# A change to a kernel

A Trainium2 kernel in raw Bass. Each change is traced through the code before it is run; then its result is given, and at the end why.

## The inputs

From the reference program:

~~~python
D_MODEL = 1024
BATCH = 1
SEQ = 512
DEPTH = 2
CHUNK = 64
Q_BLOCK = 128
N_MEM = 256
N_A_LAYERS = DEPTH // 2
N_B_LAYERS = DEPTH - N_A_LAYERS
EPS = 1e-6
M_HEADS = 4
M_HEAD_DIM = D_MODEL // M_HEADS
M_WIDTH = M_HEADS * M_HEAD_DIM
CONV_W = 4
B_HEADS = 8
QK_NOPE = 128
QK_ROPE = 64
QK_HEAD = QK_NOPE + QK_ROPE
V_HEAD = 128
B_WIDTH = B_HEADS * V_HEAD
Q_LORA = 384
KV_LORA = 256
ROPE_THETA = 10000.0
MEM_HEADS = 4
MEM_HEAD_DIM = 128
MEM_WIDTH = MEM_HEADS * MEM_HEAD_DIM
A_IN = 2 * M_WIDTH + 3 * M_WIDTH + 2 * M_HEADS + 2 * MEM_WIDTH
B_IN = Q_LORA + B_WIDTH + 2 * MEM_WIDTH
A_MIX = M_WIDTH + MEM_WIDTH
B_MIX = B_WIDTH + MEM_WIDTH
DEPTH_2 = 1
MEM_LEN = 256
POOL_WIDTH = D_MODEL // 2
POOL_WINDOWS = (2, 4, 8, 16)
POOL_GROUPS = len(POOL_WINDOWS)
POOL_GROUP_WIDTH = POOL_WIDTH // POOL_GROUPS
DIFF_HEADS = 4
DIFF_HEAD_DIM = 64
DIFF_V_DIM = 2 * DIFF_HEAD_DIM
Q_WIDTH = DIFF_HEADS * 2 * DIFF_HEAD_DIM
ATTN_WIDTH = DIFF_HEADS * DIFF_V_DIM
CROSS_HEADS = 4
def setup_inputs(seed=0):
    out = dict(first_inputs(seed))
    for name, value in second_inputs(seed + 1).items():
        if name != "x":
            out[name + "_2"] = value
    return out
def setup_inputs(seed=0):
    import zlib
    import numpy as np
    out = dict(_drawn_inputs(seed))
    spreads = {}
    factors = {'a_norm': 5.148,
     'a_conv_b': 25.289,
     'a_ig_bias': 64.0,
     'a_h_norm': 8.0,
     'b_norm': 8.0,
     'b_q_lat_norm': 8.0,
     'b_q_gain': 8.0,
     'kv_norm': 8.0,
     'kv_lat_norm': 8.0,
     'k_gain': 8.0,
     'mem_norm': 8.0,
     'mem_q_gain': 8.0,
     'mem_k_gain': 8.0,
     'g_mix_2': 17.025,
     'pool_scale_2': 48.376,
     'lambda_q1_2': 4.271,
     'lambda_k1_2': 3.102,
     'lambda_k2_2': 8.001,
     'g_subln_2': 200.0,
     'g_cross_2': 174.184,
     'g_mem_2': 64.0,
     'g_mlp_2': 26.744,
     'g_final_2': 22.599}
    for name, (base, spread) in spreads.items():
        noise = np.random.default_rng([zlib.crc32(name.encode()), seed]).standard_normal(out[name].shape)
        drawn = base * np.exp(spread * noise) if base else spread * noise
        out[name] = jnp.asarray(drawn.astype(out[name].dtype))
    for name, factor in factors.items():
        out[name] = (out[name] * factor).astype(out[name].dtype)
    return out
~~~

## The kernel

This version passes the check below. Parts that the changes do not touch are left out, as marked.

~~~python
import concourse.bass as bass
import concourse.mybir as mybir
import math
import numpy as np
from collections import Counter, deque, namedtuple
from contextlib import ExitStack
F32 = mybir.dt.float32
F32R = mybir.dt.float32r
I32 = mybir.dt.int32
BF16 = mybir.dt.bfloat16
ALU = mybir.AluOpType
ACT = mybir.ActivationFunctionType
# ... lines 13 to 16 left out
TT = SEQ // P
# ... lines 18 to 26 left out
N_MEM = 256
MT = N_MEM // P
B_HEADS = 8
# ... lines 30 to 35 left out
DIFF_HEADS = 4
DIFF_DIM = 64
LAMBDA_INIT = 0.8 - 0.6 * 1.0
CROSS_DIM = 256
# ... lines 40 to 112 left out
    after = i[None, :] > i[:, None]
    before = i[None, :] < i[:, None]
# ... lines 115 to 120 left out
def product_table():
    t = {}
    def add(name, w, K, parts, form, src, ev, tokens=SEQ, order=None, k0=0):
# ... lines 124 to 127 left out
    A, B, C = ("a_w_in",), ("b_w_in",), ("w_in_2",)
# ... lines 129 to 166 left out
PRODUCTS = product_table()
SRC_LEAD = {"hA": 2, "hB": 2, "hC": 2, "hD": 2, "hE": 2, "hK": 2, "m2T": 2}
# ... lines 169 to 176 left out
    kind, i = step[0], step[-1]
    wide_f32, turn = 1.68, 109
    if kind in ("msc", "mtp"):
        return 430 if kind == "msc" else 2 * turn
    if kind in ("csc", "ctp"):
        return 860 if kind == "csc" else 2 * turn
    if kind in ("mval", "cval"):
# ... lines 184 to 188 left out
    if kind in ("atp", "dtp"):
# ... lines 190 to 200 left out
def source_step(src, k):
# ... lines 202 to 205 left out
    if src in ("yA", "yB", "yC"):
        return ("ysplit", src, k)
    if src == "oD":
        return ("cval", k // 2)
# ... lines 210 to 212 left out
EMPTIES = {"nsq": (1,), "nrow": (1,), "hnt": (1,), "gate0": (2,), "gateT": (2,), "msc": (1,), "mtp": (1,),
           "mval": (1,), "hsc": (1, 1), "hval": (2,), "hty": (2,), "lat": (2,), "prep0": (1,), "prep1": (1,),
           "prep3": (1,), "prep4": (1,), "prep5": (1,), "prep6": (1,), "asc": (1,), "atp": (1,), "aval": (1,),
# ... lines 216 to 223 stand in the diff
           "silu": ("sig", "silu"), "ysplit": ("y_hi", "y_lo"), "conv": ("conv",),
           "hrs": ("ms", "rstd", "scaled"), "kvl0": ("sums", "ms", "rstd"), "kvl1": ("scaled",),
           "qll0": ("sums", "ms", "rstd"), "qll1": ("scaled",), "prep0": ("sums",),
           "prep1": ("sums", "ms", "rstd"), "prep2": ("sums", "nk"), "prep3": ("sums", "ms", "rstd", "kp"),
           "prep5": ("qp",), "prep6": ("scales",), "rot": ("rot",), "gateG": ("gate_sig",), "dval": ("dsum",),
# ... lines 229 to 232 left out
RING = {"hsc": 0, "hval": 0, "hty": 0}
Place = namedtuple("Place", "bank turn before after")
LATER = {}
class Plan:
    def __init__(self):
        self.order, self.done = [], set()
        self.place, self.reach, self.counts = {}, {}, Counter()
        self.filled, self.emptied = [0] * 8, [0] * 8
        self.rings, self.ring_at = [(4, 5, 6), (7,)], [0, 0]
        self.lanes, self.soon = [deque(), deque()], deque()
        self.chunks, self.n_split, self.n_fetch = [], 0, 0
# ... lines 244 to 250 stand in the diff
        self.done.add(step)
        for i, (bank, empties) in enumerate(banks):
            self.filled[bank] += 1
            before = self.emptied[bank]
            self.emptied[bank] += empties
            self.place[step, i] = Place(bank, self.filled[bank], before, self.emptied[bank])
        for signal in SIGNALS.get(step[0], ()):
            self.counts[signal] += 1
            self.reach[signal, step] = self.counts[signal]
# ... lines 260 to 270 stand in the diff
        self.last[lane] = self.clock
        for step in self.lanes[lane].popleft()[1]:
            self.put_side(lane, step)
    def advance(self, lane):
        if self.lanes[lane]:
            after, steps, lag = self.lanes[lane][0]
            if all(a in self.done for a in after) and self.clock - self.last[lane] >= lag:
                self.take(lane)
    def step(self):
# ... lines 280 to 282 left out
        for lane in (1, 0):
            self.advance(lane)
    def force(self, step):
        if any(step in group for group in self.soon):
# ... lines 287 to 289 left out
        lane = next((n for n in (0, 1) if any(step in group[1] for group in self.lanes[n])), None)
        assert lane is not None, ("nothing to wait for", step)
# ... lines 292 to 297 left out
    def need(self, *steps):
        for step in steps:
            while step not in self.done:
                self.force(step)
    def product(self, name, before_ev=(), soon=None, into=(0, 1, 2, 3)):
        pr = PRODUCTS[name]
        ks, i = k_tiles(name), 0
        for c, (k0, kk) in enumerate(pr.order):
# ... lines 306 to 316 left out
            for inner in range(kk):
                ahead = ks[min(i + SRC_LEAD.get(pr.src, 0), len(ks) - 1)]
                self.need(source_step(pr.src, ks[i]), source_step(pr.src, ahead))
                banks = [(into[j], EV_EMPTIES[pr.ev]) for j in range(n_out(name))] if i == 0 else ()
# ... lines 321 to 342 left out
    def after_residual(self, name):
        norm, turn, first = NORM_AFTER[name[:-1]], TURN_AFTER.get(name[:-1]), 4 * int(name[-1])
# ... lines 345 to 358 left out
def order_of_work():
# ... lines 360 to 363 left out
    def scales(lane, norm, row=True, after=(), lag=4000):
        p.side(lane, after, lag=0)
        p.side(lane, (), ("nsq", norm), ("nsum", norm), lag=lag)
        if row:
            p.side(lane, (), ("ndiag", norm), lag=2600)
            p.side(lane, (), ("nrow", norm), lag=2600)
    def head_norm(lane, x, n_tiles, in_softmax):
        squares = [(("hnsq", x, i),) + ((("hnr", x),) if i == n_tiles - 1 else ()) for i in range(n_tiles)]
        turn = [(("hnt", x, h),) for h in range(MEM_HEADS)]
        if in_softmax:
            for steps in turn + squares + [(("hnscale", x),)]:
                p.side(lane, (), *steps)
        else:
            for steps in squares + [()]:
                p.side(lane, (), *steps)
            for i in range(0, n_tiles, 2):
# ... lines 380 to 402 stand in the diff
    p.n_fetch = 2
    p.put(("load_x", 2))
# ... lines 405 to 420 left out
    for n in range(4):
        p.soon.append([("turn", "memT", 2 * n), ("turn", "memT", 2 * n + 1)] + squares("mem", n))
    p.soon.append([("masks",)])
    scales(0, "a", after=[("sqp", "a", 7)], lag=0)
    p.product("mqA", [("nsum", "a")])
    p.ahead = SPLIT_SLOTS
    scales(0, "mem", row=False, after=[("sqp", "mem", 3)])
    p.product("mk0", [("nsum", "mem")], into=(5, 7))
    p.product("mv0", [("nsum", "mem")])
    p.put(("gate_loads",))
    head_norm(0, "mqA", TT, True)
    head_norm(1, "mk0", MT, False)
    for q in range(4):
        p.side(1, [("turn", "hA", 2 * q + 1)], (f"gate{q}",))
    p.side(1, [("nrow", "a")], ("gateP",))
    p.side(1, (), ("gateA",))
# ... lines 437 to 444 stand in the diff
            group = [("hsc", h, si)] if si < TT else []
            group += [("hval", h, si - 1)] if si > 0 else []
            p.side(1, after if si == 0 else (), *group, lag=5000)
        p.side(1, (), ("hrs", h))
        for c in range(2):
            p.side(1, (), ("hty", h, c), lag=2600 if c else 6500)
    for h in range(M_HEADS):
        mlstm_head(h)
    p.need(("hnt", "mk0", 3), ("nrow", "a"))
    p.put(("heads",))
    for h in range(M_HEADS):
        p.product(f"qkA{h}", (), lambda j: [(("conv", h, j),)] + ([(("csilu", h),)] if j == 3 else []))
        if h >= 1:
            p.need(("hsc", h - 1, 3))
        if h >= 2:
            p.need(("hval", h - 2, 3))
# ... lines 461 to 480 left out
    for step in (("qll0",), ("qll1",)):
        p.side(1, (), step, lag=1500)
    p.product("ckvB")
    for step in (("kvl0",), ("kvl1",)):
        p.side(1, (), step, lag=1500)
    p.product("mk1")
    head_norm(0, "mk1", MT, False)
    p.product("mqB")
    head_norm(0, "mqB", TT, True)
    p.product("mv1")
    for n in range(3):
        p.side(1, (), (f"rotab{n}",), lag=1000)
    for k in range(2):
        p.side(1, (), ("lat", "latT", k))
    for k in range(3):
# ... lines 496 to 522 stand in the diff
        if q == 3:
            p.need(("aval", 1))
        p.product(f"kvB{q}")
        p.need(("lat", "qlT", 2))
        p.product(f"quB{q}")
        for n in range(7):
            p.side(1, (), (f"prep{n}", q), lag=2600)
    def gated(name):
        p.product(name, (), lambda j: [(("silu", name, j),)])
    mem_b(0)
    mem_b(2)
    p.need(("nrow", "b"))
    gated("mzB0")
    gated("mzB1")
    p.need(("kpe",))
# ... lines 538 to 562 left out
    def rotate(x):
        for i in range(TT):
            p.side(0, (), ("rot", x, i))
        for h in range(4):
            p.side(0, (), ("rtp", x, h))
# ... lines 568 to 571 left out
    units = [(h, j) for h in range(DIFF_HEADS) for j in range(TT)]
    turned, closing = None, []
    for n in range(len(units) + 6):
        group, after = [], [("rtp", "q", 3)] if n == 0 else []
        for parts in closing:
            if parts:
                group += parts.pop(0)
        if turned is not None:
            group.append(("dval", *turned))
            if turned[1] == TT - 1:
                h = turned[0]
# ... lines 583 to 594 stand in the diff
    p.need(("rtp", "q", 3))
    for g in range(POOL_GROUPS):
        p.side(1, (), ("pw", g))
    for g in range(POOL_GROUPS):
        p.side(1, [("gateG", "gC0"), ("nrow", "m2")], ("pp", g), ("ysplit", "yC", g))
# ... lines 600 to 604 left out
    p.product("ckD0")
    p.product("ckD1")
    p.rings = [(4, 5), (6, 7)]
# ... lines 608 to 614 stand in the diff
    p.product("outD1")
    p.put(("enter", "outD1"))
    scales(0, "e", after=[("sqp", "e", 7)])
# ... lines 618 to 624 left out
    for kind in ("nsq", "nsum", "ndiag", "nrow"):
# ... lines 626 to 638 left out
        self.tensor, self.first, self.tokens = tensor, first, tokens
    def at(self, part, k):
        o = (k % 2) * self.tokens
        return self.tensor[:, part, self.first + k // 2, o:o + self.tokens]
# ... lines 643 to 647 left out
    def __init__(self, arena, at=0, end=ARENA):
        self.arena, self.at, self.end = arena, at, end
    def take(self, *shape):
        n = math.prod(shape)
        assert self.at + n <= self.end, f"arena {self.at + n} > {self.end}"
        a = self.arena[:, self.at:self.at + n]
        self.at += n
        if len(shape) == 2:
            return a.rearrange("p (a b) -> p a b", a=shape[0])
        if len(shape) == 3:
            return a.rearrange("p (a b c) -> p a b c", a=shape[0], b=shape[1])
        return a
class Views:
    def __init__(self, io, mem):
        self.io, self.ps = io, mem["psum"]
        self.x_res, self.arena, self.junk = mem["x_res"], mem["arena"], mem["junk"]
        self.raw, self.w_split = mem["raw"], mem["w_split"]
        self.cols, self.rows, self.cons = mem["cols"], mem["rows"], mem["cons"]
        self.masks, self.pos, self.small = mem["masks"], mem["pos"], mem["small"]
# ... lines 667 to 682 left out
        at = Layout(self.arena)
        self.mem1 = at.take(KD, N_MEM)
        at.at = 4096
# ... lines 686 to 688 left out
        at.at = R_A
        self.row["a"] = at.take(SEQ)
        mkT_a, mv_a = at.take(MEM_HEADS, N_MEM), at.take(MT, 512)
        at = Layout(self.arena, end=R_A)
# ... lines 693 to 707 left out
        prob_a = at.take(2, N_MEM)
# ... lines 709 to 717 left out
        at = Layout(self.arena, PE_T, PE_T + 4 * SEQ)
# ... lines 719 to 722 left out
        at = Layout(self.arena, tables_at)
# ... lines 724 to 726 left out
        at = Layout(self.arena, end=tables_at)
# ... lines 728 to 731 left out
        self.prob = at.take(3, SEQ)
# ... lines 733 to 739 left out
        self.zT = [at.take(2, SEQ), Layout(self.arena, ARENA - 2048).take(2, SEQ)]
        self.pair_pe = Layout(self.arena, ARENA - 1024).take(2, TT, 2 * QK_ROPE)
# ... lines 742 to 746 left out
        self.head_raw = {"mk0": mk_raw_a, "mk1": mk_raw_b, "mqA": self.v_sb, "mqB": mq_raw_b}
        self.head_T = {"mk0": [mkT_a[:, h, :] for h in range(MEM_HEADS)],
                       "mk1": [two[:, h // 2, 6, h % 2 * N_MEM:(h % 2 + 1) * N_MEM] for h in range(MEM_HEADS)],
                       "mqA": [mqT_a[:, h, :] for h in range(MEM_HEADS)],
                       "mqB": [two[:, h // 2, 4 + h % 2, :] for h in range(MEM_HEADS)]}
        self.mv = [mv_a, two[:, :, 3, :]]
# ... lines 753 to 759 stand in the diff
        self.late = at.take(N_LATE)
        self.row["c"] = at.take(SEQ)
# ... lines 762 to 768 left out
        self.q_raw_c = Layout(self.arena, at.at).take(TT, 512)
# ... lines 770 to 772 left out
        self.cprob_c.append(Layout(self.arena, at.at).take(2, SEQ))
# ... lines 774 to 777 left out
        self.row["m2"] = self.cons[:, CON["head_rows"]:CON["head_rows"] + N_MEM]
        self.scratch["m2"] = two[:, 0, 3, 0:N_MEM + P]
        at = Layout(self.arena, N_LATE + SEQ + 8 * SEQ + 4 * SEQ + 4 * SEQ)
        self.ckT = at.take(KD, N_MEM)
        self.cv = at.take(MT, D_MODEL)
# ... lines 783 to 789 stand in the diff
        self.relu, self.sq = at.take(KD, SEQ), at.take(2, SEQ)
        self.row["e"], self.row["f"] = at.take(SEQ), at.take(SEQ)
        self.scratch["e"], self.scratch["f"] = at.take(SEQ + P), at.take(SEQ + P)
        def squares_at(ring, total, n=2):
            return Layout(self.arena, ring).take(n, SEQ), Layout(self.arena, total).take(SEQ)
        self.sq_ring, self.sq_sum = {}, {}
        for norm, ring, total in (("mem", 8192, 17424), ("a", 8192, 17424), ("b", 4096, 5120), ("c", 6144, 7168),
                                  ("d", 11328, 12352), ("e", 7232, 8256)):
            self.sq_ring[norm], self.sq_sum[norm] = squares_at(ring, total)
        self.sq_ring["m2"], self.sq_sum["m2"] = two[:, 0, 0:2, :], two[:, 0, 2, :]
        self.sq_ring["f"], self.sq_sum["f"] = at.take(5, SEQ), at.take(SEQ)
        self.tiles_of = {"mem": MT, "a": TT, "b": TT, "c": TT, "d": TT, "m2": MT, "e": TT, "f": TT}
# ... lines 802 to 805 left out
    def con(self, name, a=0, b=None, p=P):
        b = dict(CONSTS)[name] if b is None else b
# ... lines 808 to 816 left out
    def pT_rows(self, j):
        return self.arena[:, j * P:j * P + 384 * j + 384].rearrange("p (k q) -> p k q", q=384)[:, :, 0:P]
    def prob_of(self, step):
        kind, *a, h, i = step
        n = 4 * h + i
        if kind in ("msc", "mtp"):
# ... lines 823 to 829 stand in the diff
        kind, h, i = step[0], step[-2], step[-1]
        return self.stat((name, kind, (4 * h + i) % 8), n)
    def turn(self, name, k):
# ... lines 833 to 836 left out
        if name == "m2T":
            return src[:, k // 2, k % 2 * N_MEM:(k % 2 + 1) * N_MEM], self.col(gain, k), self.src[name]
# ... lines 839 to 847 left out
        kind = name.rstrip("0123456789")
        if kind == "mv":
            return self.mv[n][:, j, :]
        if kind in ("mk", "mqA", "mqB", "vA"):
            return (self.v_sb if kind == "vA" else self.head_raw[name])[:, j, :]
        if kind in ("mzA", "mzB"):
# ... lines 854 to 856 left out
        if kind in ("qlB", "quB"):
# ... lines 858 to 860 left out
        if kind in ("kC", "uC"):
            return self.raw_c[:, j, :]
        if kind in ("qC", "vC"):
# ... lines 864 to 880 left out
    def bank(self, place, p=P, n=512):
# ... lines 882 to 890 left out
NORM_AFTER = {"outA": "b", "outB": "c", "outC": "d", "outD": "e", "dn3": "f"}
TURN_AFTER = {"outA": "hB", "outB": "hC", "outC": "hD", "outD": "hE"}
SQUARES = {"mem": 4, "m2": 4}
class Marks:
# ... lines 895 to 900 left out
    def at(self, signal, step):
        return self(signal), self.plan.reach[signal, step]
    def full(self, step, i=0):
        place = self.plan.place[step, i]
        return self(f"full{place.bank}"), place.turn
    def emptied(self, step, i=0, short=0):
        place = self.plan.place[step, i]
        return self(f"empty{place.bank}"), place.after - short
# ... lines 909 to 913 left out
        kind, bank, value = self.plan.chunk_place[n]
# ... lines 915 to 920 left out
    def wait_ge(self, sem, value):
        if self.met.get(sem.name, 0) < value:
            self.met[sem.name] = value
            self.op.wait_ge(sem, value)
# ... lines 925 to 934 left out
def tensor_program(engine, v, plan, m):
    pe = Stream(engine, m, "pe_own")
    def open_bank(step, i=0):
# ... lines 938 to 940 left out
    def turn_over(step, blocks):
# ... lines 942 to 947 left out
    def wait_source(src, k):
# ... lines 949 to 951 left out
        elif made[0] in ("ysplit", "relu"):
            pe.wait_ge(*m.at("y_lo", made))
        else:
            i = k % 2 if made[0] == "cval" else 0
            pe.wait_ge(*m.emptied(made, i))
    def add_mask(out, which):
        pe.wait_ge(*m.at("masks", ("masks",)))
# ... lines 959 to 989 left out
    for step in plan.order:
        kind, a = step[0], step[1:]
# ... lines 992 to 1026 left out
        elif kind in ("gate0", "gate1", "gate2", "gate3"):
# ... lines 1028 to 1040 left out
        elif kind == "gateT":
            place, full = open_bank(step)
            pe.wait_ge(*m.at("g_m", ("gateA",)))
# ... lines 1044 to 1049 left out
        elif kind == "msc":
            layer, h, i = a
            q, kv = f"mq{layer}", "mk0" if layer == "A" else "mk1"
            place, full = open_bank(step)
            pe.wait_ge(*m.emptied(("hnt", q, h)))
            for g in range(MEM_HEADS):
                pe.wait_ge(*m.emptied(("hnt", kv, g)))
            pe.op.matmul(v.bank(place, n=N_MEM), v.head_T[q][h][:, i * P:(i + 1) * P], v.head_T[kv][h],
# ... lines 1058 to 1064 stand in the diff
            place, full = open_bank(step)
            for i in range(TT):
                pe.wait_ge(*m.emptied(("mtp", layer, h, i)))
            for j in range(MT):
                pe.wait_ge(*m.evicted("mv0" if layer == "A" else "mv1", j))
            for n in range(MT):
                t = pe.op.matmul(v.bank(place), v.mv[layer == "B"][:, n, h * P:(h + 1) * P], v.mpT[layer][:, n, :],
                                 start=n == 0, stop=n == MT - 1)
            t.then_inc(full, 1)
        elif kind == "hsc":
# ... lines 1075 to 1077 left out
            pe.wait_ge(*m.emptied(("gateT",)))
# ... lines 1079 to 1088 left out
        elif kind == "hval":
            h, i = a
            place, full = open_bank(step)
            for s in range(i + 1):
                pe.wait_ge(*m.emptied(("hsc", h, s), 1))
# ... lines 1094 to 1111 left out
        elif kind in ("prep0", "prep1"):
# ... lines 1113 to 1116 left out
        elif kind in ("prep3", "prep4"):
# ... lines 1118 to 1120 left out
        elif kind == "prep5":
            pe.wait_ge(*m.at("kp", ("prep3", a[0])))
            turn_over(step, [v.pair_pe[:, 0, i, :] for i in range(TT)])
        elif kind == "prep6":
            pe.wait_ge(*m.at("qp", ("prep5", a[0])))
            turn_over(step, [v.pair_pe[:, 1, i, :] for i in range(TT)])
        elif kind == "asc":
# ... lines 1128 to 1132 left out
            for s in (0, 1, 3, 4, 5, 6):
                pe.wait_ge(*m.emptied((f"prep{s}", p)))
            s = v.bank(place, n=ke)
            pe.op.matmul(s, nT[:, 2 + hh, qs], nT[:, hh, 0:ke], start=True, stop=False)
            pe.op.matmul(s, eT[hs, 1, qs], eT[hs, 0, 0:ke], start=False, stop=False)
# ... lines 1138 to 1144 stand in the diff
            p, hh = h // 2, h % 2
            place, full = open_bank(step)
            for j in range(TT):
                pe.wait_ge(*m.emptied(("atp", h, j)))
# ... lines 1149 to 1154 left out
        elif kind == "rtp":
            x, h = a
            pe.wait_ge(*m.at("rot", ("rot", x, TT - 1)))
            turn_over(step, [v.rot[:, i, h * P:(h + 1) * P] for i in range(TT)])
        elif kind == "dsc":
            h, j = a
            ke, qs = (j + 1) * P, slice(j * P, (j + 1) * P)
            for c in range(2):
                place, full = open_bank(step, c)
                hs = slice(c * 64, c * 64 + 64)
                pe.wait_ge(*m.emptied(("rtp", "k", h)))
                pe.wait_ge(*m.emptied(("rtp", "q", h)))
                s = v.bank(place, n=ke)
                pe.op.matmul(s, v.qTc[hs, h, qs], v.kTc[hs, h, 0:ke], start=True, stop=False)
# ... lines 1169 to 1175 stand in the diff
            place, full = open_bank(step)
            pe.wait_ge(*m.emptied(("dtp", h, j)))
            for i in range(TT):
# ... lines 1179 to 1183 left out
        elif kind == "dho":
            pe.wait_ge(*m.at("scaled", ("dhr", a[0])))
            turn_over(step, [v.o_tok[a[0] % 2][:, i, :] for i in range(TT)])
# ... lines 1187 to 1191 left out
        elif kind == "csc":
# ... lines 1193 to 1197 left out
            s = v.bank(place, n=N_MEM)
            pe.op.matmul(s, v.cqT[:, 2 * h, i * P:(i + 1) * P], v.ckT[:, 2 * h, :], start=True, stop=False)
            pe.op.matmul(s, v.cqT[:, 2 * h + 1, i * P:(i + 1) * P], v.ckT[:, 2 * h + 1, :], start=False,
# ... lines 1201 to 1207 stand in the diff
            for c in range(2):
                place, full = open_bank(step, c)
                for i in range(TT):
                    pe.wait_ge(*m.emptied(("ctp", h, i)))
                for j in range(MT):
                    pe.wait_ge(*m.evicted(f"cvD{h // 2}", j))
                for n in range(MT):
                    t = pe.op.matmul(v.bank(place), v.cv[:, n, h * CROSS_DIM + c * P:h * CROSS_DIM + (c + 1) * P],
                                     v.cpT[h % 2][:, n, :], start=n == 0, stop=n == MT - 1)
                t.then_inc(full, 1)
# ... lines 1218 to 1227 stand in the diff
    def bank(step, i=0, p=P, n=512):
        place = plan.place[step, i]
        act.wait_ge(*m.full(step, i))
        return v.bank(place, p, n), place, m(f"empty{place.bank}")
    def square(src, out, last=None):
        act.settle()
        t = act.op.activation(v.junk[:, 0:src.shape[-1]], src, ACT.Square, accum_out=out)
        if last is None:
# ... lines 1236 to 1238 left out
    def first_part(step, dst, k, scale, i=0, n=512):
        src, place, empty = bank(step, i, n=n)
        if scale is None:
# ... lines 1242 to 1246 left out
    act.op.dma_start(v.masks_in, v.io["masks"]).then_inc(m("dma_params"), 16)
# ... lines 1248 to 1250 left out
    for step in plan.order:
        kind, a = step[0], step[1:]
# ... lines 1253 to 1265 left out
        elif kind == "heads":
            act.wait_ge(*m.full(("hnt", "mk0", 3)))
            act.wait_ge(*m.full(("nrow", "a")))
            act.wait_ge(*m.at("masks", ("masks",)))
# ... lines 1270 to 1307 left out
        elif kind == "ev":
            name, j = a
            ev = PRODUCTS[name].ev
# ... lines 1311 to 1321 left out
            elif ev == "oz":
# ... lines 1323 to 1325 left out
                else:
                    act.wait_ge(*m.at("silu", ("silu", "mzA", j + 2)))
# ... lines 1328 to 1357 left out
        elif kind == "silu":
            name, j = a
            act.wait_ge(*m.evicted(name, j))
            if name == "mzA":
                sg = v.sigA[:, j % 2, :]
                if j >= 2:
                    act.wait_ge(*m.at("silu", ("silu", name, j - 2)))
            else:
                sg = v.sigB[:, 0, :]
                act.wait_ge(m("silu"), plan.reach["silu", step] - 1)
            act.op.activation(sg, v.out_of(name, j), ACT.Tanh, scale=0.5).then_inc(act.mark(*m.at("sig", step)), 1)
        elif kind == "gateP":
            g = v.gate_rows
            act.wait_ge(*m.at("g_pre", step))
# ... lines 1372 to 1375 left out
            act.op.activation(g[3], g[2], ACT.Ln, bias=1.0).then_inc(act.mark(*m.at("g_ln", step)), 1)
        elif kind == "gateT":
# ... lines 1378 to 1384 stand in the diff
            if kind == "msc":
                layer, h, i = a
                prob, pos = v.prob_of(step), v.stat(("pos", f"mq{layer}"), 16)
                scale = pos[:, i * MEM_HEADS + h:i * MEM_HEADS + h + 1]
            elif kind == "asc":
                h, j = a
                if before is None:
                    act.wait_ge(*m.at("kpe", ("kpe",)))
                prob, pos = v.prob_of(step), v.stat(("pos", h // 2), 2 * TT)
                scale = pos[:, 2 * j + h % 2:2 * j + h % 2 + 1]
            else:
                h, i = a
                prob, scale = v.prob_of(step), CROSS_DIM ** -0.5
            src, place, empty = bank(step, n=prob.shape[-1])
            act.wait_ge(*m.at("neg", step))
            act.op.activation(prob, src, ACT.Exp, bias=v.soft("mx", step, 1), scale=scale,
                              accum_out=v.soft("sm", step, 1)).then_inc(act.mark(empty, place.after), 1)
        elif kind in ("mtp", "ctp"):
            h, i = a[-2:]
            pT = v.mpT[a[0]] if kind == "mtp" else v.cpT[h % 2]
            if kind == "mtp" and h >= 1:
                act.wait_ge(*m.full(("mval", a[0], h - 1)))
            if kind == "ctp" and h >= 2:
                act.wait_ge(*m.full(("cval", h - 2), 1))
# ... lines 1409 to 1417 left out
        elif kind == "hsc":
# ... lines 1419 to 1421 left out
            if si >= 2:
                act.wait_ge(*m.emptied(("hsc", h, si - 2), 1))
            elif h >= 1:
                act.wait_ge(*m.emptied(("hsc", h - 1, si + 2), 1))
            act.wait_ge(*m.emptied(("gateT",)))
            act.op.activation(v.decay[:, si % 2, 0:n], src, ACT.Exp, bias=v.stat("a_col", 16)[:, si * 4 + h:si * 4 + h + 1]
                              ).then_inc(act.mark(empty, place.after), 1)
        elif kind == "hval":
# ... lines 1430 to 1432 left out
            act.wait_ge(*m.emptied(step, 0, 1))
# ... lines 1434 to 1438 left out
        elif kind == "ysplit":
            src, k = a
            if src == "yA":
                x = v.szT["A"][:, k - 8, :]
                act.wait_ge(*m.emptied(("mval", "A", k - 8)))
            elif src == "yB" and k < 8:
                x = v.zT[k // 2 % 2][:, k % 2, :]
                act.wait_ge(*m.emptied(("aval", k)))
                if k == 7:
                    act.wait_ge(*m.product("quB3"))
            elif src == "yB":
                x = v.szT["B"][:, k - 8, :]
                act.wait_ge(*m.emptied(("mval", "B", k - 8)))
                act.wait_ge(*m.product("quB3"))
            else:
                x = v.gT[:, k, :]
                act.wait_ge(*m.emptied(("pp", k) if k < 4 else ("dho", k - 4)))
# ... lines 1456 to 1504 left out
        elif kind == "atp":
            h, j = a
            if h >= 1:
                act.wait_ge(*m.full(("aval", h - 1)))
# ... lines 1509 to 1518 left out
        elif kind == "gateG":
            for j in range(4):
                o = v.out_of(a[0], j)
                act.wait_ge(*m.evicted(a[0], j))
                t = act.op.activation(o, o, ACT.Tanh, scale=0.5)
                if j == 3:
# ... lines 1525 to 1531 stand in the diff
                act.wait_ge(*m.full(before))
            else:
                act.wait_ge(*m.full(("nrow", "c")))
                act.wait_ge(*m.at("rot", ("rot", "q", TT - 1)))
            mx, sm = v.soft("mx", step, 2), v.soft("sm", step, 2)
            act.wait_ge(*m.at("neg", step))
            for c in range(2):
                src, place, empty = bank(step, c, n=(j + 1) * P)
                act.op.activation(v.prob_c(h, j)[:, c, 0:(j + 1) * P], src, ACT.Exp, bias=mx[:, c:c + 1],
                                  scale=DIFF_DIM ** -0.5, accum_out=sm[:, c:c + 1]
# ... lines 1542 to 1553 left out
        elif kind == "dval":
            h, j = a
            act.wait_ge(*m.emptied(step))
# ... lines 1557 to 1574 left out
def evict_waits(m, name, j):
    kind, q = name.rstrip("0123456789"), int(name[-1]) if name[-1].isdigit() else 0
# ... lines 1577 to 1582 left out
    if kind == "kvB":
        waits = [m.full(("prep4", q - 1))] if q else []
        if q == 3:
            waits.append(m.full(("aval", 1)))
# ... lines 1587 to 1607 left out
def vector_program(engine, v, plan, m):
    dve = Stream(engine, m, "dve_own")
    def bank(step, i=0, p=P, n=512):
# ... lines 1611 to 1624 left out
    def second_part(step, dst, k, scale, i=0, n=512):
# ... lines 1626 to 1650 left out
    for step in plan.order:
        kind, a = step[0], step[1:]
# ... lines 1653 to 1668 left out
        elif kind == "heads":
            dve.wait_ge(*m.full(("hnt", "mk0", 3)))
# ... lines 1671 to 1695 left out
        elif kind == "ev":
            name, j = a
            pr = PRODUCTS[name]
            ev = pr.ev
# ... lines 1700 to 1710 left out
            elif ev in ("row", "silu", "gate", "qk"):
                norm = norm_of(name)
                dve.wait_ge(*m.emptied(("nrow", norm)))
# ... lines 1714 to 1721 left out
            elif ev == "oz":
# ... lines 1723 to 1726 left out
                if h < 2:
                    dve.wait_ge(*m.emptied(("gateT",)))
# ... lines 1729 to 1740 left out
            elif ev == "relu":
                dve.wait_ge(*m.emptied(("nrow", "e")))
# ... lines 1743 to 1775 left out
        elif kind == "gateP":
            place = plan.place[("gate0",), 0]
            dve.wait_ge(*m.full(("gate0",)))
            dve.wait_ge(*m.emptied(("nrow", "a")))
# ... lines 1780 to 1789 left out
        elif kind == "gateA":
            g = v.gate_rows
            dve.wait_ge(*m.at("g_ln", ("gateP",)))
# ... lines 1793 to 1804 left out
            tensor(g[4], v.neg_m, g[6], ALU.subtract, *m.at("g_m", step))
        elif kind in ("msc", "asc", "csc"):
            if kind == "msc":
                layer, h, i = a
                prob, neg = v.prob_of(step), v.stat(("neg", f"mq{layer}"), 16)
                minus = neg[:, i * MEM_HEADS + h:i * MEM_HEADS + h + 1]
            elif kind == "asc":
                h, j = a
                prob, neg = v.prob_of(step), v.stat(("neg", h // 2), 2 * TT)
                minus = neg[:, 2 * j + h % 2:2 * j + h % 2 + 1]
# ... lines 1815 to 1826 stand in the diff
        elif kind == "mval":
            layer, h = a
            src, place, empty = bank(step)
            dve.wait_ge(*m.at("silu", ("silu", "mzA", h) if layer == "A" else ("silu", f"mzB{h // 2}", h % 2)))
            z = v.szT[layer][:, h, :]
# ... lines 1832 to 1846 left out
        elif kind == "hsc":
# ... lines 1848 to 1850 left out
            if h:
                dve.wait_ge(*m.full(("hval", h - 1, TT - 1)))
            dve.wait_ge(*m.emptied(step, 0))
            fused(v.pT_m[:, si, si * P:SEQ], src, M_DIM ** -0.5 / 4, ALU.mult, v.decay[:, si % 2, 0:n], ALU.mult,
                  empty, place.after)
        elif kind == "hval":
# ... lines 1857 to 1859 left out
            den, d2, d3, rd = (v.stat((n, h), TT)[:, i:i + 1] for n in ("den", "d2", "d3", "rd"))
# ... lines 1861 to 1866 left out
            dve.op.reciprocal(rd, d3).then_inc(dve.mark(*m.at("rd", step)), 1)
# ... lines 1868 to 1873 left out
        elif kind == "hrs":
            h = a[0]
            dve.wait_ge(*m.emptied(("hval", h, TT - 1)))
# ... lines 1877 to 1956 left out
        elif kind.startswith("prep"):
# ... lines 1958 to 1975 left out
            elif s == 3:
                dve.wait_ge(*m.at("sums", step))
                mean_square(step, v.stat(("qm", p), 2 * TT), v.stat(("kq_ss", p, 1), 2 * TT), QK_HEAD)
                if p:
                    dve.wait_ge(*m.full(("prep6", p - 1)))
# ... lines 1981 to 2001 left out
        elif kind == "aval":
# ... lines 2003 to 2005 left out
            dve.wait_ge(*m.at("silu", ("silu", f"zB{h // 2}", h % 2)))
# ... lines 2007 to 2021 left out
        elif kind == "rot":
# ... lines 2023 to 2029 left out
            rope(raw[:, i, :].rearrange("p (g n) -> p g n", n=64), v.rot[:, i, :].rearrange("p (g n) -> p g n", n=64),
                 v.rot_tmp[:, i % 2, :].rearrange("p (g n) -> p g n", n=HALF),
                 v.cosC[:, i, :].unsqueeze(1).broadcast_to([P, 8, HALF]),
# ... lines 2033 to 2047 stand in the diff
            dve.settle()
            p0, p1 = (v.prob_c(h, j)[:, c, 0:(j + 1) * P] for c in range(2))
            fused(p0, p1, c1, ALU.mult, p0, ALU.add, *m.at("prob", step))
        elif kind == "dval":
# ... lines 2052 to 2055 left out
            scalar(v.o_tok[h % 2][:, j, :], src, v.soft("ri", ("dsc", h, j), 2)[:, 0:1], ALU.mult, empty, place.after)
# ... lines 2057 to 2104 left out
        elif kind == "store":
            k = a[0]
            dve.wait_ge(*m.emptied(("nrow", "f")))
# ... lines 2108 to 2118 left out
    kind, a = step[0], step[1:]
# ... lines 2120 to 2127 left out
def gpsimd_program(engine, v, plan, m):
    pool = Stream(engine, m, "pool_own")
    pool.wait_ge(m("dma_cons"), 16)
    for step in plan.order:
        kind, a = step[0], step[1:]
# ... lines 2133 to 2151 left out
        elif kind == "heads":
            pool.wait_ge(*m.full(("hnt", "mk0", 3)))
# ... lines 2154 to 2163 left out
def sync_program(engine, v, plan, m):
    sp = Stream(engine, m, "sp_own")
    io = v.io
    for step in plan.order:
        kind, a = step[0], step[1:]
# ... lines 2169 to 2187 left out
        elif kind == "load_again":
            for h in range(MEM_HEADS):
                sp.wait_ge(*m.at("y_lo", ("ysplit", "yA", 8 + h)))
# ... lines 2191 to 2197 left out
        elif kind == "load_mem_again":
            sp.wait_ge(*m.full(("hval", M_HEADS - 1, TT - 1)))
# ... lines 2200 to 2232 left out
        sb("arena", [P, ARENA])
        mem["psum"] = ctx.enter_context(nc.psum_tensor("banks", [P, 8, 512], F32))
        sb("pos", [P, TT], I32)
        sb("masks", [P, 4, P], BF16)
# ... lines 2237 to 2313 left out
~~~

## The check

Each version is built for the chip and then run in the instruction-level simulator with its race detector on. The run must end, and the outputs must be finite and agree with the reference within bounds. A version can fail by a data race, a semaphore race, a deadlock, NaN or inf, wrong values, a read of memory that it has not written, or a refusal by the build. The simulator fills memory that was never written with NaN and refuses most reads of bytes that still belong to an earlier tile.

## Change 1, to the kernel above

~~~diff
--- before.py
+++ after.py
@@ -216,8 +216,8 @@
            "rtp": (1,), "dsc": (1, 1), "dtp": (1,), "dval": (1,), "dho": (1,), "pp": (1,), "csc": (1,),
            "ctp": (1,), "cval": (2, 2)}
 EV_EMPTIES = {"cols": 1, "row": 1, "silu": 1, "gate": 1, "qk": 1, "oz": 2, "kv": 2, "copy": 1, "relu": 1, "res": 1}
-SIGNALS = {"masks": ("masks",), "gateP": ("g_pre", "g_ln"), "gateA": ("g_m",), "msc": ("neg", "prob"),
-           "asc": ("neg", "prob"), "dsc": ("neg", "prob"), "csc": ("neg", "prob"), "hval": ("rd",),
+SIGNALS = {"masks": ("masks",), "gateP": ("g_pre", "g_ln"), "gateA": ("g_m",), "msc": ("neg",), "norm": ("prob",),
+           "asc": ("neg",), "dsc": ("neg",), "csc": ("neg",), "hval": ("rd",),
            "rotab1": ("red",), "rotab2": ("sin", "cos"), "late": ("dots", "l_exp", "lam"),
            "store": ("out",), "turn": ("t_hi", "t_lo"), "sqa": ("sq",), "sqp": ("sq_sum",), "nsum": ("ms", "rstd"), "ndiag": ("diag",),
            "hnsq": ("sums",), "hnr": ("ms", "rstd"), "hnsc": ("scaled",), "hnscale": ("scales",),
@@ -244,7 +244,7 @@
         self.parted = Counter()
         self.chunk_place = []
         self.clock, self.last = 0.0, [0, 0]
-        self.ahead = 2
+        self.ahead, self.held = 2, {}
     def put(self, step, banks=()):
         assert step not in self.done, step
         self.order.append(step)
@@ -260,11 +260,24 @@
     def put_side(self, lane, step):
         ring = RING.get(step[0], lane)
         banks = []
+        if step[0] == "exp":
+            self.held = {bank: s for bank, s in self.held.items() if s != step[1:]}
         for empties in EMPTIES.get(step[0], ()):
-            self.ring_at[ring] += 1
-            banks.append((self.rings[ring][self.ring_at[ring] % len(self.rings[ring])], empties))
+            bank = self.next_bank(ring)
+            banks.append((bank, empties))
+            if step[0] in ("msc", "asc", "dsc", "csc"):
+                self.held[bank] = step
         self.clock += side_ns(step)
         self.put(step, banks)
+    def next_bank(self, ring):
+        banks = self.rings[ring]
+        for n in range(1, len(banks) + 1):
+            bank = banks[(self.ring_at[ring] + n) % len(banks)]
+            if bank not in self.held:
+                self.ring_at[ring] += n
+                return bank
+        self.need(("exp", *self.held[banks[(self.ring_at[ring] + 1) % len(banks)]]))
+        return self.next_bank(ring)
     def side(self, lane, after, *steps, lag=2600):
         self.lanes[lane].append((tuple(after), steps, lag + (LATER.get(steps[0], 0) if steps else 0)))
     def take(self, lane):
@@ -380,23 +393,27 @@
                 p.side(lane, (), ("hnsc", x, i), ("hnsc", x, i + 1))
             for steps in turn:
                 p.side(lane, (), *steps)
-    def rounds(lane, units, scores, turn_over, values, after, values_after=(), depth=1, lag=4400):
-        complete, first = None, True
-        for n in range(len(units) + depth):
+    def rounds(lane, units, scores, turn_over, values, after, values_after=(), lag=3000, wait=1300):
+        complete = None
+        for n in range(len(units) + 3):
             group = []
+            needed = list(after) if n == 0 else []
             if complete is not None:
-                group.append((values, *complete))
+                group += values(complete)
+                needed += values_after(complete) if callable(values_after) else values_after
                 complete = None
-            if n < len(units):
-                group.append((scores, *units[n]))
-            if n >= depth:
-                u = units[n - depth]
+            if 2 <= n < len(units) + 2:
+                u = units[n - 2]
                 group.append((turn_over, *u))
                 if u[-1] == TT - 1:
                     complete = u[:-1]
-            p.side(lane, after if first else values_after if group[0][0] == values else (), *group, lag=lag)
-            first = False
-        p.side(lane, values_after, (values, *complete), lag=1000)
+            if 1 <= n <= len(units):
+                group.append(("norm", scores, *units[n - 1]))
+            if n < len(units):
+                group.append((scores, *units[n]))
+            p.side(lane, needed, *group, lag=lag)
+            if n < len(units):
+                p.side(lane, (), ("exp", scores, *units[n]), lag=wait)
     for n in range(2):
         p.put(("load_x", n))
         p.put(("fetch", n))
@@ -437,8 +454,8 @@
     p.side(1, (), ("gateT",), lag=14000)
     p.product("mzA", [("nrow", "a")], lambda j: [(("silu", "mzA", j),)])
     units = [("A", h, i) for h in range(MEM_HEADS) for i in range(TT)]
-    rounds(0, units, "msc", "mtp", "mval",
-           [("hnscale", "mqA"), ("silu", "mzA", 3), ("hnt", "mk0", 3)], lag=8000)
+    rounds(0, units, "msc", "mtp", lambda u: [("mval", *u)],
+           [("hnscale", "mqA"), ("silu", "mzA", 3), ("hnt", "mk0", 3)], lag=6000)
     def mlstm_head(h):
         after = [("gateT",), ("csilu", h), ("ev", f"ozA{h}", 3), ("ev", f"vA{h - h % 2}", 3)]
         for si in range(TT + 1):
@@ -496,27 +513,13 @@
         p.side(1, (), ("lat", "qlT", k))
     p.side(1, [("rotab2",)], ("kpe",))
     def mla(h0):
-        units = [(h, j) for h in (h0, h0 + 1) for j in range(TT)]
-        complete = None
-        for n in range(len(units) + 3):
-            group, after = [], []
-            if complete is not None:
-                group += [("aval", complete), ("ysplit", "yB", complete)]
-                after.append(("silu", f"zB{complete // 2}", complete % 2))
-                if complete == B_HEADS - 1:
-                    after.append(("ev", "quB3", 3))
-                complete = None
-            if n < len(units):
-                group.append(("asc", *units[n]))
-                after.append(("prep6", h0 // 2))
-            if 2 <= n < len(units) + 2:
-                group.append(("atp", *units[n - 2]))
-                if units[n - 2][1] == TT - 1:
-                    complete = units[n - 2][0]
-            p.side(0, after, *group, lag=2800)
+        rounds(0, [(h, j) for h in (h0, h0 + 1) for j in range(TT)], "asc", "atp",
+               lambda u: [("aval", *u), ("ysplit", "yB", *u)], [("prep6", h0 // 2)],
+               lambda u: [("silu", f"zB{u[0] // 2}", u[0] % 2)] + ([("ev", "quB3", 3)] if u[0] == B_HEADS - 1 else []),
+               lag=1700, wait=1200)
     def mem_b(h0):
-        rounds(0, [("B", h, i) for h in (h0, h0 + 1) for i in range(TT)], "msc", "mtp", "mval",
-               [("hnscale", "mqB"), ("hnt", "mk1", 3)], [("silu", f"mzB{h0 // 2}", 1)], depth=2, lag=2800)
+        rounds(0, [("B", h, i) for h in (h0, h0 + 1) for i in range(TT)], "msc", "mtp", lambda u: [("mval", *u)],
+               [("hnscale", "mqB"), ("hnt", "mk1", 3)], [("silu", f"mzB{h0 // 2}", 1)], lag=1600, wait=1200)
     def latents(q):
         if q >= 1:
             p.need(("prep6", q - 1))
@@ -583,12 +586,16 @@
                 after = [("gateG", "gC4")]
                 closing.append([[("dhs", h)], [("dhr", h)], [("dho", h), ("ysplit", "yC", 4 + h)]])
             turned = None
-        if n < len(units):
-            group.append(("dsc", *units[n]))
         if 2 <= n < len(units) + 2:
             turned = units[n - 2]
             group.append(("dtp", *turned))
-        p.side(0, after, *group, lag=4000)
+        if 1 <= n <= len(units):
+            group.append(("norm", "dsc", *units[n - 1]))
+        if n < len(units):
+            group.append(("dsc", *units[n]))
+        p.side(0, after, *group, lag=2600)
+        if n < len(units):
+            p.side(0, (), ("exp", "dsc", *units[n]), lag=1400)
     p.product("gC4", (), lambda j: [(("gateG", "gC4"),)] if j == 3 else [])
     p.need(("rot", "k", 3))
     p.product("uC")
@@ -608,7 +615,8 @@
     for g in range(2):
         p.product(f"cqD{g}", [("nrow", "d")])
         for n in (2 * g, 2 * g + 1):
-            rounds(n % 2, [(n, i) for i in range(TT)], "csc", "ctp", "cval", (), [("ev", f"cvD{g}", MT - 1)])
+            rounds(n % 2, [(n, i) for i in range(TT)], "csc", "ctp", lambda u: [("cval", *u)], (),
+                   [("ev", f"cvD{g}", MT - 1)])
     for g in range(2):
         p.product(f"cvD{g}")
     p.product("outD0")
@@ -753,7 +761,7 @@
         self.head_gain = {"mk0": self.col("mem_k_gain", 0), "mk1": self.col("mem_k_gain", 1),
                           "mqA": self.col("mem_q_gain", 0), "mqB": self.col("mem_q_gain", 1)}
         self.szT = {"A": szT_a, "B": szT_b}
-        self.mprob = {"A": [prob_a[:, n, :] for n in range(2)],
+        self.mprob = {"A": [prob_a[:, 0, :], prob_a[:, 1, :], self.arena[:, 17424:17424 + N_MEM]],
                       "B": [self.zT[1].rearrange("p a b -> p (a b)")[:, n * N_MEM:(n + 1) * N_MEM] for n in range(3)]}
         self.mpT = {"A": pT_a, "B": two[:, :, 2, :]}
         at = Layout(self.arena)
@@ -783,7 +791,7 @@
         self.cqT = at.take(8, SEQ)
         self.cpT = [at.take(MT, SEQ), at.take(MT, SEQ)]
         at = Layout(self.arena)
-        self.cprob = [at.take(2, N_MEM), at.take(2, N_MEM)]
+        self.cprob = [at.take(3, N_MEM), at.take(3, N_MEM)]
         self.row["d"], self.scratch["d"] = at.take(SEQ), at.take(SEQ + P)
         at = Layout(self.arena)
         self.out_sb = at.take(KD, SEQ)
@@ -823,7 +831,7 @@
             return self.mprob[a[0]][n % len(self.mprob[a[0]])]
         if kind in ("asc", "atp"):
             return self.prob[:, n % 3, 0:(i + 1) * P]
-        return self.cprob[h % 2][:, i % 2, :]
+        return self.cprob[h % 2][:, (4 * (h // 2) + i) % 3, :]
     def prob_c(self, h, j):
         return self.cprob_c[(4 * h + j) % 3]
     def soft(self, name, step, n=1):
@@ -1058,7 +1066,7 @@
                          start=True, stop=True).then_inc(full, 1)
         elif kind == "mtp":
             layer, h, i = a
-            pe.wait_ge(*m.at("prob", ("msc", layer, h, i)))
+            pe.wait_ge(*m.at("prob", ("norm", "msc", layer, h, i)))
             turn_over(step, [v.prob_of(step)[:, n * P:(n + 1) * P] for n in range(MT)])
         elif kind == "mval":
             layer, h = a
@@ -1138,7 +1146,7 @@
             add_mask(s[:, j * P:], 3).then_inc(full, 1)
         elif kind == "atp":
             h, j = a
-            pe.wait_ge(*m.at("prob", ("asc", h, j)))
+            pe.wait_ge(*m.at("prob", ("norm", "asc", h, j)))
             turn_over(step, [v.prob_of(step)[:, k * P:(k + 1) * P] for k in range(j + 1)])
         elif kind == "aval":
             h = a[0]
@@ -1169,7 +1177,7 @@
                 add_mask(s[:, j * P:], 1).then_inc(full, 1)
         elif kind == "dtp":
             h, j = a
-            pe.wait_ge(*m.at("prob", ("dsc", h, j)))
+            pe.wait_ge(*m.at("prob", ("norm", "dsc", h, j)))
             turn_over(step, [v.prob_c(h, j)[:, 0, k * P:(k + 1) * P] for k in range(j + 1)])
         elif kind == "dval":
             h, j = a
@@ -1201,7 +1209,7 @@
                          stop=True).then_inc(full, 1)
         elif kind == "ctp":
             h, i = a
-            pe.wait_ge(*m.at("prob", ("csc", h, i)))
+            pe.wait_ge(*m.at("prob", ("norm", "csc", h, i)))
             turn_over(step, [v.prob_of(("csc", h, i))[:, n * P:(n + 1) * P] for n in range(MT)])
         elif kind == "cval":
             h = a[0]
@@ -1218,10 +1226,10 @@
 def prob_before(step):
     kind, *a, h, i = step
     turned = {"msc": "mtp", "asc": "atp", "dsc": "dtp", "csc": "ctp"}[kind]
+    n = 4 * (h // 2 if kind == "csc" else h) + i - 3
+    n = divmod(n, 4)
     if kind == "csc":
-        n = (h, i - 2) if i >= 2 else (h - 2, i + 2)
-    else:
-        n = divmod(4 * h + i - (3 if kind in ("asc", "dsc") or a == ["B"] else 2), 4)
+        n = (2 * n[0] + h % 2 if n[0] >= 0 else -1, n[1])
     return (turned, *a, *n) if n[0] >= 0 else None
 def scalar_program(engine, v, plan, m):
     act = Stream(engine, m, "act_own")
@@ -1378,7 +1386,8 @@
             src, place, empty = bank(step)
             act.op.activation(v.stat("a_col", 16), src[:, 0:16], ACT.Copy).then_inc(empty, 1)
             act.op.activation(v.stat("floor", 16), src[:, 16:32], ACT.Exp).then_inc(act.mark(empty, place.after), 1)
-        elif kind in ("msc", "asc", "csc"):
+        elif kind == "exp" and a[0] != "dsc":
+            step, kind, a = a, a[0], a[1:]
             before = prob_before(step)
             if before is not None:
                 act.wait_ge(*m.full(before))
@@ -1525,7 +1534,8 @@
                     t.then_inc(act.mark(*m.at("gate_sig", step)), 1)
                 else:
                     t.then_inc(act.tick(), 1)
-        elif kind == "dsc":
+        elif kind == "exp":
+            step, a = a, a[1:]
             h, j = a
             before = prob_before(step)
             if before is not None:
@@ -1815,12 +1825,14 @@
             else:
                 h, i = a
                 prob, minus = v.prob_of(step), -CROSS_DIM ** -0.5
-            mx, sm = v.soft("mx", step, 1), v.soft("sm", step, 1)
+            mx = v.soft("mx", step, 1)
             src, place, empty = bank(step, n=prob.shape[-1])
             dve.op.tensor_reduce(mx, src, AX_X, ALU.max).then_inc(dve.tick(), 1)
             dve.settle()
             scalar(mx, mx, minus, ALU.mult, *m.at("neg", step))
-            dve.wait_ge(*m.emptied(step))
+        elif kind == "norm" and a[0] != "dsc":
+            prob, sm = v.prob_of(a), v.soft("sm", a, 1)
+            dve.wait_ge(*m.emptied(a))
             dve.op.reciprocal(sm, sm).then_inc(dve.tick(), 1)
             dve.settle()
             scalar(prob, prob, sm, ALU.mult, *m.at("prob", step))
@@ -2033,15 +2045,18 @@
                  v.sinC[:, i, :].unsqueeze(1).broadcast_to([P, 8, HALF]), *m.at("rot", step))
         elif kind == "dsc":
             h, j = a
-            mx, sm, ri = (v.soft(n, step, 2) for n in ("mx", "sm", "ri"))
-            c1 = v.soft("c1", step, 1)
+            mx = v.soft("mx", step, 2)
             for c in range(2):
                 src, place, empty = bank(step, c, n=(j + 1) * P)
                 dve.op.tensor_reduce(mx[:, c:c + 1], src, AX_X, ALU.max).then_inc(dve.tick(), 1)
             dve.settle()
             scalar(mx, mx, -DIFF_DIM ** -0.5, ALU.mult, *m.at("neg", step))
+        elif kind == "norm":
+            h, j = a[1:]
+            sm, ri = (v.soft(n, a, 2) for n in ("sm", "ri"))
+            c1 = v.soft("c1", a, 1)
             for c in range(2):
-                dve.wait_ge(*m.emptied(step, c))
+                dve.wait_ge(*m.emptied(a, c))
             dve.op.reciprocal(ri, sm).then_inc(dve.tick(), 1)
             dve.settle()
             fused(c1, ri[:, 1:2], v.stat("lam", 4)[:, 3:4], ALU.mult, sm[:, 0:1], ALU.mult)
~~~

### Trace

**Step 1. Inventory.**
- `SIGNALS`: `prob` moves from the four score kinds to a new kind `norm`; `exp` has no signal.
- `Plan.held`, `put_side`, `next_bank`: side ring banks carrying scores are skipped until `exp`.
- `rounds`: values, turn(n-2), norm(n-1), scores(n), then a separate `exp(n)`.
- A heads, `mla`, `mem_b`, differential loop, cross heads: use that form.
- `mprob["A"]`: third slot at arena 17424..17680.
- `cprob`: two slots become three per parity, so `row["d"]` and `scratch["d"]` move by 512.
- `prob_of`, `prob_before`: modulo 3 for every kind.
- PE: `mtp/atp/dtp/ctp` wait on the `norm` step's `prob`.
- ACT: exponentials run under `exp`. DVE: max and `neg` under the score step, reciprocal and scaling under `norm`.

**Step 2. Names and counts.** For `("exp","msc","A",0,0)`, `step, kind, a = a, a[0], a[1:]` evaluates its right side first, giving step `("msc","A",0,0)`, kind `"msc"`, a `("A",0,0)`. So `m.at("neg", step)`, `bank(step)` and `v.soft("mx", step, 1)` find keys that exist. In `norm`, `step` stays `("norm","msc",...)`; `m.at("prob", step)` matches `self.reach[signal, step]` and the PE's `("norm", "msc", layer, h, i)`. `m.emptied(a)` uses the score step's place. For dsc, `h, j = a[1:]` with a = `("dsc",h,j)` and `soft(n, a, 2)` sees kind `"dsc"`. Both semaphores still rise on DVE only, in plan order. No key is missing.

**Step 3. Run `rounds` by hand for A, 16 units.**
n=0: msc0, exp0. n=1: norm0, msc1, exp1. n=2: mtp0, norm1, msc2, exp2. n=3: mtp1, norm2, msc3, exp3. n=5: mtp3 and `complete=("A",0)`. n=6: mval(A,0), mtp4, norm5, msc6, exp6. n=16: mtp14, norm15. n=17: mtp15. n=18: mval(A,3).
Does any wait point forward? `norm(k)` waits for `exp(k)`'s empty increment, one trip earlier. `mtp(k)` waits for `norm(k)`, one trip earlier. ACT's `mtp` with h≥1 waits for full `mval(h-1)`; at n=6 mval(A,0) stands ahead of mtp4. The same placement serves `aval` before `atp`. All printed waits point backward.

**Step 4. Probability slots.** Can `exp(n)` overwrite a slot still being read? Slot is n%3. exp3 has `prob_before` n = 4*0+3-3 = 0, so it waits for full `mtp0`, put at n=2. The PE attaches `full` to its transposes, so slot 0 has been read, and norm0 preceded mtp0 through `prob`. For the cross heads, head 2, i=0: n = 4*1+0-3 = 1, divmod (0,1), giving `("ctp",0,1)`; the slot is (4+0)%3 = 1, and head 0's i=1 used slot 1. Head 3, i=2: n=3, giving `("ctp",1,3)`; slots 6%3=0 and 3%3=0 agree. Head 1, i=0: n=-3, divmod (-1,1), so n[0]=-1 and None is returned. Each parity has its own lane, so order holds.

**Step 5. PSUM banks.** Between msc and exp, lane 1 may place hsc on ring 0. Would it take the score bank, leaving ACT at hsc waiting for a fill that itself waits for an exp later in ACT's order? `self.held[bank] = step` followed by `if bank not in self.held` prevents it. With 5 held and the index at 4, hsc's two calls give 6 and then 4, distinct. Dsc holds two of (4,5,6); the second call cannot return the first bank because it is already held, and lane 0's next entry is the exp that drops both. With rings (4,5) and (6,7) one csc holds one bank per ring, leaving one. At exp the dictionary comprehension drops every bank of `step[1:]`, so the recursive `need` is not reached on these paths. `cval` takes both banks, but it is alone in the final trip of its round, after all that round's exps.

**Step 6. Bank access and counts.** DVE's reduce waits for `full`; ACT waits for `neg`, made after `dve.settle()` and the reduce, so the two engines do not meet in a bank. The PSUM page of the Trainium skill makes even two reads of one bank and quadrant by different engines a collision, so this order matters; `act.wait_ge(*m.at("neg", step))` gives it. EMPTIES is 1 for msc/asc/csc and (1,1) for dsc, matched by one ACT increment each.

**Step 7. Statistics.** `soft` rotates over eight units. Is `sm` rewritten by ACT before DVE finishes with it? exp(n+8) waits for `neg(n+8)`, long after norm(n), whose reciprocal is followed by `dve.settle()` and the scaling. `ri` of dsc unit n is read by dval at trip n+3, before norm(n+8). `mx` of n is read by exp(n), and norm(n) on DVE waited on that exp's bank increment before the rewrite. `dve.settle()` also separates reciprocal from its scalar use, as the VectorE page demands for a same-engine read after write.

**Step 8. Third A slot.** 17424 is the sum buffer for `mem` and `a`. Is a sum live at exp(A,0,2)? Both nsums precede products mqA and mk0, and msc waits for `hnt` of both; the PE finishes matmuls in order, so those reads have ended. Does `row["a"]`, `mkT_a` or `mv_a` cover 17424? They occupy R_A to R_A+2560, and R_A stands in a left-out line. The printed lines do not show an overlap, nor do they exclude one. `zT[1]` and `pair_pe` at the arena's end serve layer B, which starts after the A values feed outA.

**Step 9. Cross layout.** cprob now ends at 1536, row d at 2048, scratch d at 2688, 512 more than before. The tensors after `late` and `row["c"]` there belong to block C, and d is formed only after outC's residual. ckT begins at N_LATE+8704, so it is not reached. The owner of 2176..2688 is in left-out lines.

**Step 10. First waits and values.** `kpe`, `nrow c` and `rot` waits stay in the branches taken when `before is None`. `mla` drops `prep6` from later trips, but lane FIFO puts them after trip 0, and the PE still waits for prep results. `values_after` is joined exactly at the trip that places values. The removed trailing values entry is replaced by trip len+2. Arithmetic per unit is unchanged.

**Step 11. Weighing.** No printed line yields a forward wait, a miscounted semaphore or an early slot rewrite. The riskiest access is the exp into 17424; its order against the old sums closes through msc's `hnt` waits, while static disjointness rests on unseen sizes. A pass is forecast, with a live neighbour at 17424 giving a race or wrong values as the main remaining chance.

Verdict before the run: it passes the check (chance of passing: 76 in 100).

### Result

The version passed the check.

## Why change 1 passed

A near version deadlocked:

~~~text
DeadlockException: Deadlock detected!
simulate(): machine quiescent with 48 timeline(s) still parked — deadlock:
  core 0 I-1025: parked on SemWait { wait: SyncWait { sync_type: semaphore, id: 120, ant_name: Some("full5"), wait_mode: sem_ge_imm, wait_value: Some(13), wait_reg: None }, receive_overhead_ns: 4 }
  core 0 I-147: parked on SemWait { wait: SyncWait { sync_type: semaphore, id: 106, ant_name: Some("w_lo"), wait_mode: sem_ge_imm, wait_value: Some(66), wait_reg: None }, receive_overhead_ns: 0 }
[cut]
~~~

From that version to this one:

~~~diff
--- before.py
+++ after.py
@@ -245,5 +245,5 @@
         self.chunk_place = []
         self.clock, self.last = 0.0, [0, 0]
-        self.ahead = 2
+        self.ahead, self.held = 2, {}
     def put(self, step, banks=()):
         assert step not in self.done, step
@@ -261,9 +261,22 @@
         ring = RING.get(step[0], lane)
         banks = []
+        if step[0] == "exp":
+            self.held = {bank: s for bank, s in self.held.items() if s != step[1:]}
         for empties in EMPTIES.get(step[0], ()):
-            self.ring_at[ring] += 1
-            banks.append((self.rings[ring][self.ring_at[ring] % len(self.rings[ring])], empties))
+            bank = self.next_bank(ring)
+            banks.append((bank, empties))
+            if step[0] in ("msc", "asc", "dsc", "csc"):
+                self.held[bank] = step
         self.clock += side_ns(step)
         self.put(step, banks)
+    def next_bank(self, ring):
+        banks = self.rings[ring]
+        for n in range(1, len(banks) + 1):
+            bank = banks[(self.ring_at[ring] + n) % len(banks)]
+            if bank not in self.held:
+                self.ring_at[ring] += n
+                return bank
+        self.need(("exp", *self.held[banks[(self.ring_at[ring] + 1) % len(banks)]]))
+        return self.next_bank(ring)
     def side(self, lane, after, *steps, lag=2600):
         self.lanes[lane].append((tuple(after), steps, lag + (LATER.get(steps[0], 0) if steps else 0)))
~~~

In this change a score's bank is emptied by a separate, later `exp` entry: ACT marks `empty` only there. Lane 1 may place steps between the two, and `RING` sends `hsc`, `hval` and `hty` to ring 0, `(4, 5, 6)`, which the lane 0 scores also use.

The near version takes banks by plain rotation, `self.ring_at[ring] += 1`. An intervening step can therefore be given the score's bank. The body of `open_bank` is left out. By the counts in `put`, the new fill should need the empties of the `exp`, while ACT, following `plan.order`, would stand at the intervening step waiting for that fill, ahead of the `exp` that frees the bank. PE and ACT then wait on each other.

The message fits: one instruction is parked on `full5` with `wait_value: Some(13)`, a bank of that ring. It names neither step nor engine, so an `hsc` or `hval` placed over an `msc` is likely, not shown. The wait on `w_lo` is likely a consequence.

The passing version records `self.held[bank] = step`, skips with `if bank not in self.held`, and drops the entry when `exp` is placed. The deciding rule comes from the code: a bank may not be refilled in plan order before its emptying step when the engine that empties it would first stand waiting for that fill or for PE work behind it.

On a chip. No chip run of this version is shown, and a pass in the simulator leaves that open.

The trace in hindsight. The forecast was right. Step 5 decided it: it posed the near version's very cycle and closed it with `held`.

Step 8 is false in "Both nsums precede products mqA and mk0": `("nsum", "a")` and `("nsum", "mem")` are passed as `before_ev`, so they are asked for before evictions. Its conclusion stands, since `msc` waits for `hnt` of both, which follows those evictions.

The other numbers recount: 16 units ending at trip 18, `("ctp", 1, 3)` for head 3, R_A plus 2560, 1536, 2048, 2688 and 8704.

Steps 8 and 9 rested on left-out lines for R_A and for the neighbours of 17424 and 2176..2688; the pass settles these doubts for the check's run.

To carry over. When a change splits a step so that a PSUM bank is emptied by a later entry of a static order, check that no other lane sharing the ring can be given that bank between the two entries.
